# A change to a kernel

A Trainium2 kernel in raw Bass. Each change is traced through the code before it is run; then its result is given, and at the end why.

## The inputs

From the reference program:

~~~python
D_MODEL = 1024
BATCH = 1
SEQ = 256
DEPTH = 2
GRID_W = 64
CTX_LEN = 256
EPS = 1e-6
CONV_DIM = 512
CONV_K = 31
MLSTM_HEADS = 4
MLSTM_DIM = 1024
MLSTM_HEAD_DIM = MLSTM_DIM // MLSTM_HEADS
MLSTM_CHUNK = 64
M_INIT = -1e30
ATTN_HEADS = 8
ATTN_KV_HEADS = 2
ATTN_GROUP = ATTN_HEADS // ATTN_KV_HEADS
ATTN_HEAD_DIM = 64
ATTN_DIM = ATTN_HEADS * ATTN_HEAD_DIM
KV_DIM = ATTN_KV_HEADS * ATTN_HEAD_DIM
Q_BLOCK = 128
ROPE_THETA = 10000.0
D_FF = 2816
FFN_CONV_K = 3
N_BRANCH = 3
IN_SIZES = (2 * CONV_DIM, 3 * MLSTM_DIM, MLSTM_DIM, 4 * MLSTM_HEADS, ATTN_DIM, KV_DIM, KV_DIM, N_BRANCH * D_MODEL)
N_IN = sum(IN_SIZES)
HEAD_DIM = 64
ROT_DIM = HEAD_DIM // 4
ROPE_THETA_2 = 500000.0
DIFF_HEADS = 4
DIFF_VDIM = 2 * HEAD_DIM
SB_HEADS = 8
MOBA_HEADS = 8
MOBA_BLOCK = 256
MOBA_TOPK = 3
MOBA_Q_CHUNK = 64
FFN_DIM = 2816
NORM_EPS = 1e-6
DIFF_QK_W = DIFF_HEADS * 2 * HEAD_DIM
DIFF_W = DIFF_HEADS * DIFF_VDIM
SB_W = SB_HEADS * HEAD_DIM
MOBA_W = MOBA_HEADS * HEAD_DIM
def setup_inputs(seed=0):
    out = dict(first_inputs(seed))
    for name, value in second_inputs(seed + 1).items():
        if name != "x":
            out[name + "_2"] = value
    return out
def setup_inputs(seed=0):
    import zlib
    import numpy as np
    out = dict(_drawn_inputs(seed))
    spreads = {}
    factors = {'norm1_w': 4.37,
     'norm2_w': 4.007,
     'branch_gate_b': 8.0,
     'conv_dw_b': 3.169,
     'conv_ln_w': 6.954,
     'conv_ln_b': 5.573,
     'mlstm_norm_w': 8.0,
     'q_norm_w': 8.0,
     'k_norm_w': 8.0,
     'ffn_conv_b': 3.202,
     'diff_norm_g_2': 16.924,
     'g_ffn1_pre_2': 11.202,
     'g_ffn1_post_2': 22.498,
     'g_mix_post_2': 12.475,
     'g_ffn2_pre_2': 15.287,
     'g_ffn2_post_2': 30.911,
     'lam_q1_2': 2.833,
     'g_mix_pre_2': 3.004}
    for name, (base, spread) in spreads.items():
        noise = np.random.default_rng([zlib.crc32(name.encode()), seed]).standard_normal(out[name].shape)
        drawn = base * np.exp(spread * noise) if base else spread * noise
        out[name] = jnp.asarray(drawn.astype(out[name].dtype))
    for name, factor in factors.items():
        out[name] = (out[name] * factor).astype(out[name].dtype)
    return out
~~~

## The kernel

This version passes the check below. Parts that the changes do not touch are left out, as marked.

~~~python
from contextlib import ExitStack
import numpy as np
import concourse.bass as bass
from concourse import mybir
F32 = mybir.dt.float32
ACT = mybir.ActivationFunctionType
ALU = mybir.AluOpType
AX = mybir.AxisListType
P = 128
D = 1024
KD = D // P
SEQ = 256
# ... lines 13 to 15 left out
DEPTH = 2
# ... lines 17 to 22 left out
HD = 256
QT = NT // P
AH = 8
DH = 64
FF = 2816
FK = FF // P
# ... lines 29 to 33 left out
BIG = 1e30
FLOOR_MAX = 88.0
# ... lines 36 to 41 stand in the diff
TAPS_AT = [[0, 3, 4, 3, 4, 3, 4, 3], [0, 3, 2, 3, 3, 2, 3, 3]]
DIFF_NORM_AT = [10, 12]
RING = 4
FIRST_WEIGHTS = 7
SLOT = 2048
BANKS = 8
SUM_RING = 3
HALF_TILES = [4, 4, 3]
# ... lines 50 to 55 left out
O_AQ = O_G + 4 * HEADS
# ... lines 57 to 81 left out
def constants():
# ... lines 83 to 125 left out
    put("strict", (i[:, None] < i[None, :]).astype(np.float32))
    put("low", np.where(i[:, None] < i[None, :], 0.0, -BIG))
# ... lines 128 to 133 stand in the diff
class Block:
    def __init__(self, slot, n, per, cols):
        self.slot, self.n, self.per, self.cols, self.after = slot, n, per, cols, None
# ... lines 137 to 139 left out
class Pair:
    def __init__(self, units, h, first):
        self.units, self.h, self.wide = units, h, h == 2 * P
# ... lines 143 to 151 left out
        self.opens = {p for i, p in enumerate(order) if all(self.at[o][0] is not self.at[p][0] for o in order[:i])}
# ... lines 153 to 155 left out
    def columns(self, p, n=1):
        a = self.at[p][1] * self.h
        return slice(a, a + n * self.h)
class Plan:
# ... lines 160 to 162 left out
        self.units, self.blocks, self.weights, self.pairs, self.n_chunks = {}, {}, [], {}, 0
        self.per_bank, self.per_slot = [0] * BANKS, [0] * RING
    def take_units(self, name, n):
        out = []
        for _ in range(n):
            b = self.bank_at % BANKS
            out.append(Unit(b, self.bank_uses[b], self.per_bank))
            self.bank_uses[b] += 1
            self.bank_at += 1
        self.units.setdefault(name, []).extend(out)
        return out
# ... lines 174 to 181 left out
    def take_blocks(self, name, dram, n, cols, first=0):
        out = []
        for _ in range(n):
            s = self.slot_at % RING
            out.append(Block(s, self.slot_uses[s], self.per_slot, cols))
            self.slot_uses[s] += 1
            self.slot_at += 1
        self.blocks.setdefault(name, []).extend(out)
        self.weights.append((out, dram, first, cols))
        return out
    def gemm(self, name, dram, n_blocks, cols, n_units, first=0):
        units, blocks = self.take_units(name, n_units), self.take_blocks(name, dram, n_blocks, cols, first)
        for b, block in enumerate(blocks):
            block.after = units[((b + 1) * n_units + n_blocks - 1) // n_blocks - 1]
    def paired_down(self, name, first_chunk):
        for p in range(KD // 2):
            units = self.pair(name, P)
            for c in range(3):
                block = self.take_blocks(name, name, 1, 4 * HALF_TILES[c] * P, 3 * p + c)[0]
                block.after = units[1] if c == 2 else Chunk(1, first_chunk + 2 * p + c)
    def pair(self, name, h, leads=True):
        units = self.take_units(name, 4 if h == 2 * P else 2)
        pairs = self.pairs.setdefault(name, [])
        pairs.append(Pair(units, h, leads and not pairs))
        return units
    def pair_in(self, name, h, j, leads=False):
        units = self.pair(name, h, leads)
        self.take_blocks(name, name, 1, SLOT, j)[0].after = units[2] if h == 2 * P else units[1]
    def paired(self, name, n, h, norm=None):
        for j in range(n):
            self.pair_in(name, h, j, True)
# ... lines 213 to 224 stand in the diff
        if m < 5:
            self.take_at(f"anorm{l}.{m}", 5 + 2 * (m % 2))
# ... lines 227 to 229 left out
    def rows(self, l, c):
        self.gemm(f"rows{l}.{c}", f"ada{l}", 2, SLOT, 1, 2 * c)
    def with_chunks(self, name, dram, n_blocks, cols, per_block, l, chunks):
        for b in range(n_blocks):
            self.gemm(name, dram, 1, cols, per_block, b)
            if b < len(chunks):
                if b:
                    self.take_units(f"columns{l}.{chunks[b - 1]}", 1)
                self.rows(l, chunks[b])
        self.take_units(f"columns{l}.{chunks[-1]}", 1)
def make_plan():
    plan = Plan()
    for l in range(DEPTH):
        full = l < DEPTH - 1
        nq = QT if full else QT // 2
        if l == 0:
            plan.take_units(f"norm1{l}", 1)
            for i, c in enumerate(EARLY):
                plan.rows(l, c)
# ... lines 249 to 258 stand in the diff
            plan.pair_in(f"conv{l}", h, j)
        plan.gemm(f"gate_parts{l}", f"gate{l}", 1, KD * 32, 1)
        plan.bank_at += -plan.bank_at % BANKS
        for j in range(KD // 2):
            plan.pair_in(f"k{l}", 2 * P, j)
            plan.bank_at += 4
            if j == 0:
# ... lines 266 to 273 stand in the diff
            plan.take_units(f"v{l}", 1)
            plan.blocks[f"v{l}"][-1].after = plan.units[f"v{l}"][-1]
        for n in range((HEADS - 1) * QT):
            value_unit(n)
            if n == MEAN_AT:
                plan.take_units(f"lnm{l}", 1)
            if n == VARIANCE_AT:
                plan.take_units(f"lnv{l}", 1)
        plan.take_units(f"gateT{l}", 2)
        for h in range(HEADS):
            plan.take_units(f"qk{l}.{h}", QT)
            plan.take_units(f"A{l}.{h}.0", 1)
            if h >= 2:
                plan.take_units(f"hT{l}.{h - 2}", 2)
            if h in (1, 2):
                value_unit((HEADS - 1) * QT + 2 * h - 1)
            if h:
                plan.take_units(f"pv{l}.{h - 1}.1", nq)
# ... lines 292 to 298 left out
        for n in range(-2, len(jobs)):
# ... lines 300 to 307 left out
            for m, half in gate_parts(l, n):
                if half == 0:
                    if m % 2 == 0:
                        plan.take_blocks(f"gt{l}", f"gt{l}", 1, SLOT, m // 2)
                    plan.take_at(f"gt{l}", 7)
                    plan.blocks[f"gt{l}"][-1].after = plan.units[f"gt{l}"][-1]
# ... lines 314 to 316 left out
        units, blocks = plan.take_units(f"pj{l}", KD), plan.take_blocks(f"pj{l}", f"pj{l}", 2, SLOT)
        blocks[0].after, blocks[1].after = units[3], units[7]
        h = 2 * P if full else P
        for j in range(KD // 2):
            plan.pair_in(f"ga{l}", h, j)
            if j % 2 == 0:
                plan.take_blocks(f"ap{l}", f"ap{l}", 1, SLOT, j // 2)
            plan.take_units(f"ap{l}", 2)
            plan.blocks[f"ap{l}"][-1].after = plan.units[f"ap{l}"][-1]
        for j in range(KD // 2):
# ... lines 327 to 335 stand in the diff
            block = plan.take_blocks(f"dn{l}", f"dn{l}", 1, 4 * HALF_TILES[q % 3] * P, q)[0]
            block.after = (units[2] if full else units[1]) if q % 3 == 2 else plan.chunk()
            if full and q in COLUMNS_AFTER:
                plan.take_units(f"columns{l + 1}.{COLUMNS_AFTER[q]}", 1)
            if full and q < 2 * len(EARLY):
                c = EARLY[q // 2]
                if q % 2 == 0:
                    plan.take_units(f"rows{l + 1}.{c}", 1)
                block = plan.take_blocks(f"rows{l + 1}.{c}", f"ada{l + 1}", 1, SLOT, 2 * c + q % 2)[0]
                block.after = plan.units[f"rows{l + 1}.{c}"][0] if q % 2 else plan.chunk()
    plan.before2 = (list(plan.bank_uses), list(plan.slot_uses))
    plan.bank_at += -plan.bank_at % BANKS
    plan.slot_at += -plan.slot_at % RING
    plan.per_bank, plan.per_slot = [0] * BANKS, [0] * RING
    n_weights = len(plan.weights)
    for f in (1, 2):
        plan.paired(f"f{f}up", FK, P, f"f{f}pre")
# ... lines 353 to 386 left out
        plan.per_bank[b] = plan.bank_uses[b] - plan.before2[0][b]
    for s in range(RING):
        plan.per_slot[s] = plan.slot_uses[s] - plan.before2[1][s]
    plan.weights1, plan.weights2 = plan.weights[:n_weights], plan.weights[n_weights:]
# ... lines 391 to 436 left out
def build(nc, dram, out, plan, weights):
    ctx = ExitStack()
    with ctx:
        def sb(name, cols):
            return ctx.enter_context(nc.sbuf_tensor(name, [P, cols], F32))
        def sem(name):
            return ctx.enter_context(nc.semaphore(name))
# ... lines 444 to 471 left out
        mod = little(DEPTH, 48, 2)
        s1, s2 = little(KD, 2), little(KD, 2)
# ... lines 474 to 484 left out
        def p1(l, name, i=0, n=1):
            o = l * N1 + OFF1[name] + i
            return par[:, o:o + n]
# ... lines 488 to 594 left out
        def emptied(eng, u, l=0):
            eng.wait_ge(bank_free[u.bank], count(u, 0, l) + 1)
# ... lines 597 to 612 left out
        block = ctx.enter_context(nc.Block())
        @block.sync
        def _(sp):
            inputs = [(con[:, 0:NCON_FIRST], dram["con"][:, 0:NCON_FIRST]), (res[:, :, 0:CTX], dram["ctx"]),
                      (res[:, :, X0:NT], dram["x"])]
            def wait_done(b, i=0, i_step=0, l=0):
                if isinstance(b.after, Chunk) and b.after.part == 0:
                    sp.wait_ge(chunk1_done, b.after.n + 1)
                elif isinstance(b.after, Chunk):
                    sp.wait_ge(chunk_done, b.after.n + l * CHUNKS2 + 1)
                else:
                    sp.wait_ge(bank_full[b.after.bank], count(b.after, i, l, i_step) + 1)
# ... lines 625 to 632 left out
            def stream(segments, previous, l=None):
                p = 0
                for blocks, array, first, cols in segments:
# ... lines 636 to 640 left out
                    while j < n:
                        if j == RING and looped:
                            with sp.Fori(0, looped) as i:
                                for r in range(RING):
                                    b = blocks[r]
                                    wait_done(b, i, span(b, blocks[r + RING]), 0 if l is None else l)
# ... lines 647 to 692 left out
        def _(pe):
# ... lines 694 to 760 left out
            def rows(l, c):
                u = plan.units[f"rows{l}.{c}"][0]
                begin(u)
                for half, b in enumerate(plan.blocks[f"rows{l}.{c}"]):
                    landed(b)
                    mm = row_products(u, b, half)
                mm.then_inc(bank_full[u.bank], 1)
# ... lines 768 to 774 left out
            def columns(l, c):
                u = plan.units[f"columns{l}.{c}"][0]
                emptied(pe, plan.units[f"rows{l}.{c}"][0])
                begin(u)
                nc.tensor.transpose(bank[u.bank][:, 0:P], mrow[:, ROW_PLACE[c], :], ident).then_inc(bank_full[u.bank], 1)
            def chunks_after(l, chunks, per):
                def after(m):
                    b = m // per
                    if m % per == per - 1 and b < len(chunks):
                        if b:
                            columns(l, chunks[b - 1])
                        rows(l, chunks[b])
                return after
# ... lines 788 to 853 left out
            def head_norms(l, full):
                def after(m):
# ... lines 856 to 960 left out
            def in_pairs(l, c0):
# ... lines 962 to 966 left out
                def in_pair(name, j, x, midway=None):
                    pair = plan.pairs[name][j]
                    t1, t2, t4, t3 = in_turned(l, pair.wide)
                    act = Halves(hn, lambda k: t1[:, k, :], lambda k: t2[:, k, :], lambda k: t4[:, k, :], 0, KD // 2,
                                 0 if pair.wide else X0, pair.h, lead_wait if x == 0 else lambda what, k: None,
# ... lines 972 to 1008 left out
            def ffn1(l, c0):
# ... lines 1010 to 1016 left out
                base = l * (FK + 3 * KD // 2)
                for j, b in enumerate(plan.blocks[f"up{l}"]):
# ... lines 1019 to 1024 stand in the diff
                    elif what != "b22" and k == 0:
                        pe.wait_ge(turned1_ready, T.next(turned1_ready))
                for q, b in enumerate(plan.blocks[f"dn{l}"]):
# ... lines 1028 to 1031 left out
                    last = seven(b, (base + FK + q) % SUM_RING, plan.pairs[f"dn{l}"][p], n, act, psums_made, psums_used,
                                 c == 0, c == 2)
                    if c < 2:
                        last.then_inc(chunk1_done, 1)
# ... lines 1036 to 1039 left out
            for l in range(DEPTH):
                full = l < DEPTH - 1
                c0 = 0 if full else X0
                if l == 0:
                    pe.wait_ge(inputs_landed, 16 * 3)
                    pe.wait_ge(silu_c, T.next(silu_c))
                    norm_sums(f"norm1{l}", 0, midway=lambda: rows(l, EARLY[0]))
                    for i, c in enumerate(EARLY):
                        if i:
                            rows(l, c)
                        if i in (1, 3):
# ... lines 1051 to 1060 stand in the diff
                product(bank[uk.bank][:, 0:NT], b, 0, hn, 0, NT).then_inc(bank_full[uk.bank], 1)
                begin(uv)
# ... lines 1063 to 1072 left out
                for half in range(2):
                    for x in range(4):
                        k = 4 * half + x
                        mm = nc.tensor.matmul(bank[u.bank][32 * x:32 * x + 32, :], ring_t[:, b.slot * SLOT + 32 * k:b.slot * SLOT + 32 * k + 32],
# ... lines 1077 to 1088 left out
                                     ).then_inc(bank_full[u.bank], 1)
                    at_point(0)
# ... lines 1091 to 1103 stand in the diff
                        if h * QT + t == MEAN_AT:
                            column_sums(f"lnm{l}", ones, [lsq[:, 0, c0:NT]], [[conv_done]])
# ... lines 1106 to 1116 left out
                for m, u in enumerate(plan.units[f"pj{l}"]):
                    b = plan.blocks[f"pj{l}"][m // 4]
                    if m % 4 == 0:
                        landed(b)
# ... lines 1121 to 1127 stand in the diff
                    pe.wait_ge(h2_ready, T.next(h2_ready))
                elif what != "b22" and k == 0:
# ... lines 1130 to 1132 left out
            def ffn(f, l):
                base = (DEPTH + 2 * l + f - 1) * (FK + 3 * KD // 2) + 12 * (l + f - 1)
                for j, b in enumerate(plan.blocks[f"f{f}up"]):
                    act = Halves(hn, lambda k: hn[:, k, 0:P], lambda k: hn[:, 4 + k, 0:P], lambda k: hn[:, k, P:2 * P],
                                 0, KD // 2, X0, P, up_wait if j == 0 else lambda what, k: None)
                    seven(b, (base + j) % SUM_RING, plan.pairs[f"f{f}up"][j], KD // 2, act, sums_made, sums_used, True, True, l)
# ... lines 1139 to 1145 left out
                for q, b in enumerate(plan.blocks[f"f{f}dn"]):
# ... lines 1147 to 1151 left out
                    last = seven(b, (base + FK + q) % SUM_RING, plan.pairs[f"f{f}dn"][p], n, act, sums_made, sums_used,
                                 c == 0, c == 2, l)
                    if c < 2:
                        last.then_inc(chunk_done, 1)
# ... lines 1156 to 1284 left out
        def _(act):
# ... lines 1286 to 1295 left out
            def step(ins):
                ins.then_inc(act_step, 1)
                return A.sent(act_step)
            def own(n):
                act.wait_ge(act_step, A.at(act_step, n))
# ... lines 1301 to 1306 left out
            def squares(src, c0, wait, ready):
                for k in range(KD):
# ... lines 1309 to 1318 stand in the diff
                        act.wait_ge(mod_ready, A.next(mod_ready))
                    act.wait_ge(scaled, A.next(scaled))
                    for half, (a, b) in enumerate(((0, CTX), (X0, NT))):
                        if a < c0:
                            continue
                        ins = a_(hn[:, k, a:b], hn[:, k, a:b], ACT.Identity, bias=mod[:, l, m + k, 1 - half:2 - half])
# ... lines 1325 to 1344 left out
            def mlstm(l, full):
# ... lines 1346 to 1361 left out
                def head_rms(h):
                    emptied(act, plan.units[f"pv{l}.{h}.1"][-1])
                    for t in range(t_first, QT):
                        last = step(a_(rstd[:, 0:HD], hacc[:, h % 2, t, :], ACT.Square, accum_out=ssq[:, h % 2, t:t + 1]))
                        own(last)
                    last = step(a_(hr[:, h % 2, t_first:QT], ssq[:, h % 2, t_first:QT], ACT.Ln, bias=eps, scale=1.0 / HD))
# ... lines 1368 to 1419 left out
            def conv_norm(l, c0, n):
# ... lines 1421 to 1427 left out
                if n == VARIANCE_AT + 2:
                    for m in range(CK):
                        act.wait_ge(lnz_ready, A.next(lnz_ready))
                        x = cacc[:, m, c0:NT]
                        a_(x, x, ACT.Silu, bias=p1(l, "clb", m)).then_inc(conv_h, 1)
            def rows(l, c):
                u = plan.units[f"rows{l}.{c}"][0]
                full_bank(u)
                a_(mrow[:, ROW_PLACE[c], :], bank[u.bank][:, 0:P], ACT.Copy).then_inc(bank_free[u.bank], 1)
            def columns(l, c):
                u = plan.units[f"columns{l}.{c}"][0]
# ... lines 1439 to 1450 stand in the diff
            a_(silu_cc[:, :, 0:2], cc, ACT.Silu).then_inc(silu_c, 1)
# ... lines 1452 to 1454 left out
            for i, c in enumerate(EARLY):
                rows(0, c)
# ... lines 1457 to 1462 left out
            for l in range(DEPTH):
# ... lines 1464 to 1470 stand in the diff
                    full_bank(u)
                    if x >= 2:
                        emptied(act, pairs[x - 2].unit(1))
# ... lines 1474 to 1479 stand in the diff
                            a_(qa[:, 2 * j + i, c0:NT], in_mix(l, j)[:, i * w:(i + 1) * w], ACT.Copy).then_inc(aq_copied, 1)
# ... lines 1481 to 1498 left out
                a_(gbuf[:, 0, :], bank[u.bank][:, :], ACT.Identity, bias=p1(l, "gb")).then_inc(bank_free[u.bank], 1)
                for j in range(KD // 2):
# ... lines 1501 to 1508 left out
                    if j == 0:
                        act.wait_ge(gate_abs, A.next(gate_abs))
                        last = step(a_(gbuf[:, 1, :], gbuf[:, 1, :], ACT.Exp, scale=-1.0))
                        own(last)
                        a_(gbuf[:, 1, :], gbuf[:, 1, :], ACT.Ln, bias=one).then_inc(gate_ln, 1)
                A.next(aqn_ready)
# ... lines 1515 to 1522 stand in the diff
                    x = o_of(l)[0][:, 2 * j:2 * j + 2, :]
                    a_(x, x, ACT.Sigmoid).then_inc(osig_ready, 1)
                for j in range(4):
# ... lines 1526 to 1533 stand in the diff
                for n in range((HEADS - 1) * QT):
# ... lines 1535 to 1540 left out
                for m in range(KD):
                    x = gates1[:, m, c0:NT]
                    a_(x, x, ACT.Sigmoid, bias=p1(l, "bgb", m)).then_inc(gates1_ready, 1)
                def branch_gate(j):
                    x = IN_PAIRS + j if j < 4 else IN_PAIRS + 2 * j - 4
                    emptied(act, pairs[x].unit(4))
                    for i in range(2):
                        e = branch_mix(l, j % 2)[:, i * w:(i + 1) * w]
                        ins = a_(e, e, ACT.Sigmoid, bias=p1(l, "bgb", KD + 2 * j + i))
# ... lines 1550 to 1561 left out
                for j in range(4):
                    in_product(IN_PAIRS + 12 + j)
# ... lines 1564 to 1570 stand in the diff
                    full_bank(u)
                    if p >= 2:
# ... lines 1573 to 1575 left out
                    act.wait_ge(taps_done, A.next(taps_done, 2))
                    a_(fsil[:, j % 2, 0:w], cv[:, (2 * j + 1) % 4, 0:w], ACT.Silu).then_inc(silu_ready, 1)
# ... lines 1578 to 1584 stand in the diff
                    emptied(act, pairs[j].unit(4))
                    for n in (2 * j, 2 * j + 1):
                        a_(cv[:, n % 4, 0:w], mix1[:, j % 2, (n % 2) * w:(n % 2 + 1) * w], ACT.Identity, bias=p1(l, "fcb", n),
                           scale=p1(l, "fcw", 3 * n + 1)).then_inc(cv_mid, 1)
                swish(FK - 1)
                A.next(hid_ready, 2)
                pairs = plan.pairs[f"dn{l}"]
                if full:
                    table(EXP_LN)
                    for q in range(3 * KD // 2):
# ... lines 1595 to 1598 left out
                        if q < 2 * len(EARLY) and q % 2:
                            rows(l + 1, EARLY[q // 2])
# ... lines 1601 to 1611 left out
            def layer2(l):
# ... lines 1613 to 1635 left out
                def up(name):
# ... lines 1637 to 1684 left out
                def exps(n):
# ... lines 1686 to 1690 left out
                    else:
                        act.wait_ge(amax_ready, A.next(amax_ready))
                        last = step(a_(au2[:, n % 2, :], au2[:, n % 2, :], ACT.Exp, scale=-1.0))
# ... lines 1694 to 1737 left out
        def _(dve):
# ... lines 1739 to 1742 left out
            def step(ins):
                ins.then_inc(dve_step, 1)
                return V.sent(dve_step)
            def own(n):
                dve.wait_ge(dve_step, V.at(dve_step, n))
            def summed(k, c0):
# ... lines 1749 to 1751 left out
                if k:
                    ins = v.tensor_tensor(hn[:, 0, c0:NT], hn[:, 0, c0:NT], hn[:, k, c0:NT], ALU.add)
# ... lines 1754 to 1760 left out
            def norm1(l, c0, gain, after_half=None, modulate=None):
                dve.wait_ge(rstd_ready, V.next(rstd_ready))
                for k in range(KD):
                    if k % 4 == 0 and modulate:
                        modulate(k // 4)
                    if k == KD - 2 and after_half:
                        after_half()
                    for half, (a, b) in enumerate(((0, CTX), (X0, NT))):
                        if a < c0:
                            continue
                        ins = v.scalar_tensor_tensor(hn[:, k, a:b], res[:, k, a:b], gain[:, k, 1 - half:2 - half],
                                                     rstd[:, a:b], ALU.mult, ALU.mult)
                        if half == 0:
                            step(ins)
                    ins.then_inc(scaled, 1)
# ... lines 1776 to 1807 left out
            def mlstm(l, full):
# ... lines 1809 to 1812 left out
                def weights_of(h, d):
# ... lines 1814 to 1819 left out
                    def arg(x):
                        j, t0, m, mc = ps[x]
                        dst = warg[:, (args[0] + x) % 2, 0:m * P]
                        ins = v.scalar_tensor_tensor(dst, bank[u.bank][:, t0 * P - c0:(t0 + m) * P - c0],
# ... lines 1824 to 1826 left out
                    def weigh(x):
                        j, t0, m, _ = ps[x]
                        dve.wait_ge(w_exp, V.next(w_exp))
                        ins = v.tensor_tensor(pw[d][:, cols[x]:cols[x] + m * P], warg[:, (args[0] + x) % 2, 0:m * P],
# ... lines 1831 to 1846 left out
                def collect(h, d):
                    row = 32 * d + h
                    units = plan.units[f"pv{l}.{h}.{d}"]
                    for n, u in enumerate(units):
                        t = t_first + n
                        full_bank(u)
                        last = step(v.tensor_scalar(den[:, d, h % 2, t:t + 1], bank[u.bank][:, HD:HD + 1], -1.0,
                                                    emT[:, t * P + row:t * P + row + 1], ALU.mult, ALU.max))
                    own(last)
                    for n, u in enumerate(units):
                        x = den[:, d, h % 2, t_first + n:t_first + n + 1]
                        last = step(v.tensor_tensor(x, x, bank[u.bank][:, HD:HD + 1], ALU.max))
# ... lines 1859 to 1923 left out
            def attention1(l, finish_last_head, gate_last_head):
                scale = DH ** -0.5
                jobs = attention_jobs(l)
                def maxima(n):
                    _, keys, _, _ = jobs[n]
                    for q, u in enumerate(plan.units[f"as{l}.{n}"]):
                        full_bank(u)
                        last = step(v.tensor_reduce(nmax[:, n % 4, q:q + 1], bank[u.bank][:, 0:keys], AX.X, ALU.max,
# ... lines 1932 to 1979 left out
            def merge(l, c0, w, pairs, in_last):
# ... lines 1981 to 2027 left out
                for p in range(KD // 2):
# ... lines 2029 to 2036 left out
                    for i in range(2):
                        m = 2 * p + i
                        for a in range(c0, NT, SEQ):
                            ins = v.scalar_tensor_tensor(res[:, m, a:a + SEQ], e[:, i * w + a - c0:i * w + a - c0 + SEQ],
# ... lines 2041 to 2054 left out
            def conv_taps(l, c0, n):
                seg = slice(0, 2) if c0 == 0 else slice(1, 2)
                for k in range(taps_made[l], min(TAPS, taps_made[l] + n)):
                    for m in range(CK):
# ... lines 2059 to 2063 left out
                        else:
                            own(tap_step[m])
                            ins = v.scalar_tensor_tensor(dst, src, wk, dst, ALU.mult, ALU.add)
                            tap_step[m] = step(ins)
                taps_made[l] = min(TAPS, taps_made[l] + n)
            def modulation(l, part, m0, n, norm_w, sc, s_):
                bias = p1(l, "ada_b", m0, n).unsqueeze(2).to_broadcast([P, n, 2])
                own(step(v.tensor_tensor(mod[:, l, m0:m0 + n, :], part, bias, ALU.add)))
                w8 = p1(l, norm_w, 0, KD).unsqueeze(2).to_broadcast([P, KD, 2])
                v.scalar_tensor_tensor(s_, mod[:, l, sc:sc + KD, :], 1.0, w8, ALU.add, ALU.mult
                                       ).then_inc(mod_ready, 1)
                V.sent(mod_ready)
                dve.wait_ge(mod_ready, V.at(mod_ready, V.made["mod_ready"]))
# ... lines 2077 to 2084 left out
            def sums_of(l, x):
# ... lines 2086 to 2089 left out
                else:
                    dve.wait_ge(psums_used, DEPTH * (FK + 3 * KD // 2) - SUM_RING + at_ + 1)
                dve.wait_ge(slot_landed[b.slot], (count(b, 0, l) + 1) * 16)
                a11, a12, a21, a22 = (ring_t[:, b.slot * SLOT + q * n * P:b.slot * SLOT + (q + 1) * n * P] for q in range(4))
                s1, s2, s4 = (wsum[:, (DEPTH * (FK + 3 * KD // 2) + at_) % SUM_RING, i, 0:n * P] for i in range(3))
# ... lines 2095 to 2099 left out
                v.tensor_tensor(s2, s1, a11, ALU.subtract).then_inc(sums_made, 1)
                dve.wait_ge(sums_made, V.at(sums_made, V.sent(sums_made)))
                v.tensor_tensor(s4, a12, s2, ALU.subtract).then_inc(sums_made, 1)
                V.sent(sums_made)
            def halves1(src, k0, n, c0, h, sums_, made, each, part=0, t3=None):
# ... lines 2105 to 2112 left out
                if part in (0, 2):
# ... lines 2114 to 2118 left out
                    v.tensor_tensor(t3 if t3 is not None else b12, b22, b12, ALU.subtract).then_inc(turned1_ready, 1)
# ... lines 2120 to 2163 left out
            def mix_first(pair, dst, first):
# ... lines 2165 to 2168 left out
                ins = v.tensor_tensor(seg[:, 0:2], bank[u.bank][:, pair.columns(2, 2)].rearrange("p (s c) -> p s c", c=h),
# ... lines 2170 to 2177 left out
                v.tensor_tensor(seg[:, 2], bank[u.bank][:, pair.columns(7)], seg[:, 1], ALU.add).then_inc(bank_free[u.bank], 1)
            def mix_last(pair, dst):
# ... lines 2180 to 2183 left out
                ins = v.tensor_tensor(seg[:, 1:4:2], seg[:, 1:3],
# ... lines 2185 to 2194 left out
            def first_modulation(l, half):
                emptied(dve, plan.units[f"columns{l}.{EARLY[2 * half + 1]}"][0])
                for m in (4 * half, KD + 4 * half):
                    bias = p1(l, "ada_b", m, 4).unsqueeze(2).to_broadcast([P, 4, 2])
                    last = step(v.tensor_tensor(mod[:, l, m:m + 4, :], mod[:, l, m:m + 4, :], bias, ALU.add))
# ... lines 2200 to 2212 left out
            for l in range(DEPTH):
# ... lines 2214 to 2290 left out
                        in_last(first + j, dst)
                v.memset(vaug[:, :, :, HD:HD + 1].rearrange("p t h o -> p (t h) o"), 1.0).then_inc(v_room, 1)
# ... lines 2293 to 2300 stand in the diff
                halves1(hn, 0, KD // 2, c0, h, triple(turned_t, 0, KD // 2, h), h_ready, KD // 2, 2)
                def segs(a):
                    return a.rearrange("p (s t) -> p s t", t=SEQ)
                def taps(j):
                    for tap in (0, 2):
                        for n in (2 * j, 2 * j + 1):
# ... lines 2307 to 2312 left out
                            ins = v.scalar_tensor_tensor(dst[:, :, a], src[:, :, b], p1(l, "fcw", 3 * n + tap),
# ... lines 2314 to 2329 left out
                pairs = plan.pairs[f"up{l}"]
                for j in range(FK):
# ... lines 2332 to 2338 left out
                        product_of(j - 1)
# ... lines 2340 to 2345 stand in the diff
                        first_modulation(l + 1, 1)
                    if not full:
                        for c in range(3):
                            if 3 * p + c + 2 < 3 * KD // 2:
                                sums1(FK + 3 * p + c + 2)
# ... lines 2351 to 2356 left out
                    for i in range(2):
                        m = 2 * p + i
                        for a in range(c0, NT, SEQ):
                            ins = v.scalar_tensor_tensor(res[:, m, a:a + SEQ], mix1[:, p % 2, i * w + a - c0:i * w + a - c0 + SEQ],
                                                         mod[:, l, 40 + m, 0:1] if a else mod[:, l, 40 + m, 1:2],
# ... lines 2362 to 2376 left out
            def layer2(l):
                X = slice(X0, NT)
                hn_halves = (hn, 0, KD // 2, X0, hn[:, 0:4, 0:P], hn[:, 4:8, 0:P], hn[:, 0:4, P:2 * P])
                def pre(t3=None):
# ... lines 2381 to 2385 left out
                    for p in range(KD // 2):
                        dve.wait_ge(pre_sq, V.next(pre_sq))
                        if p:
                            if p > 1:
                                own(last)
                            ins = v.tensor_tensor(sq2[:, 0:2, :], sq2[:, 0:2, :], sq2[:, 2 * p:2 * p + 2, :], ALU.add)
                            if p < KD // 2 - 1:
                                last = step(ins)
# ... lines 2394 to 2409 left out
                def halves(src, k0, n, c0, t1, t2, t4, made, upto, part=0, t3=None):
# ... lines 2411 to 2416 left out
                    if part in (0, 2):
# ... lines 2418 to 2420 left out
                        v.tensor_tensor(t3 if t3 is not None else b12, b22, b12, ALU.subtract).then_inc(turned_ready, 1)
# ... lines 2422 to 2425 left out
                def mix_y(j, y, dst):
# ... lines 2427 to 2429 left out
                    v.tensor_tensor(seg[:, 0:2], bank[y.bank][:, P:3 * P].rearrange("p (s c) -> p s c", c=P),
                                    one2[:, j % 2, :].unsqueeze(1).to_broadcast([P, 2, P]), ALU.add).then_inc(mix_step, 1)
# ... lines 2432 to 2442 left out
                def post_pairs(f):
                    name, base = f"f{f}dn", (f - 1) * FFN2 + FK
                    units = plan.units[name]
                    for p in range(KD // 2):
# ... lines 2447 to 2455 left out
                        if p >= 2:
# ... lines 2457 to 2459 left out
                            ins = v.tensor_tensor(hn[:, 0:2, X], hn[:, 0:2, X], hn[:, 2 * p - 2:2 * p, X], ALU.add)
# ... lines 2461 to 2472 left out
                def rescaled(norm_follows):
# ... lines 2474 to 2479 left out
                    for k in range(0, KD, 2):
                        last = step(v.tensor_tensor(yb[:, k:k + 2, :], yb[:, k:k + 2, :],
# ... lines 2482 to 2487 left out
                def up(name):
# ... lines 2489 to 2509 left out
                last = step(v.tensor_scalar(hpost[:, 0:KD], p2(l, "f1post", 0, KD), 0.5, None, ALU.mult))
                last = step(v.tensor_scalar(hpost[:, KD:2 * KD], p2(l, "f2post", 0, KD), 0.5, None, ALU.mult))
# ... lines 2512 to 2522 left out
                for j in range(12):
# ... lines 2524 to 2541 left out
                    else:
                        emptied(dve, units[2 * j + 1], l)
                        last = step(times_rstd(qk2[:, 2 * j:2 * j + 2, :]))
                own(last)
                own(tables)
                for i in range(2):
                    dve.wait_ge(swap_landed[i], 16 * 6 * (l + 1))
                    for x in range(4):
# ... lines 2550 to 2552 left out
                        last = step(v.tensor_tensor(q, q, cos, ALU.mult))
# ... lines 2554 to 2574 left out
                def finish(n):
                    if n < 16:
                        dve.wait_ge(aexp_ready, V.next(aexp_ready, 2))
                        r = asum[:, n % 4, :]
                        last = step(v.reciprocal(r, r))
# ... lines 2580 to 2584 left out
                        if n < 8:
                            own(step(v.tensor_scalar(r, r, lam, None, ALU.mult)))
                            for q, t in enumerate(tiles_):
                                last = step(v.tensor_scalar(x[:, t], x[:, t], r[:, q:q + 1], None, ALU.mult))
                            own(last)
                            y, r0 = pr2[:, (n - 1) % 4, :], asum[:, (n - 1) % 4, :]
                            for q, t in enumerate(tiles_):
                                ins = v.scalar_tensor_tensor(x[:, t], y[:, t], r0[:, q:q + 1], x[:, t], ALU.mult, ALU.add)
# ... lines 2593 to 2658 left out
        def _(pool):
            G = Tally()
            g = nc.gpsimd
            paired = [(b, KD // 2) for b in plan.blocks["up0"]]
            paired += [(b, HALF_TILES[c % 3]) for c, b in enumerate(plan.blocks["dn0"])]
            for x, (b, n) in enumerate(paired):
# ... lines 2665 to 2668 left out
                s1, s2, s4 = (wsum[:, x % SUM_RING, i, 0:n * P] for i in range(3))
# ... lines 2670 to 2674 left out
                g.tensor_tensor(s2, s1, a11, ALU.subtract).then_inc(psums_made, 1)
                pool.wait_ge(psums_made, G.sent(psums_made))
                g.tensor_tensor(s4, a12, s2, ALU.subtract).then_inc(psums_made, 1)
# ... lines 2678 to 2696 left out
def columns(v):
    return np.asarray(v).reshape(-1, P).T
def feature_major(x):
    return np.ascontiguousarray(np.asarray(x).T.reshape(KD, P, -1).transpose(1, 0, 2))
def layouts(inp):
# ... lines 2702 to 2709 left out
    for l in range(DEPTH):
        def p1(name, a):
            put(l * N1 + OFF1[name], a)
# ... lines 2713 to 2723 left out
        pair = interleaved(f["ffn_conv_w"][l][:, :FF], f["ffn_conv_w"][l][:, FF:])
# ... lines 2725 to 2737 left out
        aq = win[:, O_AQ:O_AQ + AH * DH].reshape(D, AH, DH)[:, head_order].reshape(D, AH * DH)
# ... lines 2739 to 2798 left out
~~~

## The check

Each version is built for the chip and then run in the instruction-level simulator with its race detector on. The run must end, and the outputs must be finite and agree with the reference within bounds. A version can fail by a data race, a semaphore race, a deadlock, NaN or inf, wrong values, a read of memory that it has not written, or a refusal by the build. The simulator fills memory that was never written with NaN and refuses most reads of bytes that still belong to an earlier tile. The race detector takes semaphore waits and drains, with what follows from them, as order. Queue order serves between TensorE's matmuls and transposes, except in the row-tile case below; on another engine it does not order a compute instruction's write after an earlier compute instruction's read, whatever the distance. It also counts as data races, when nothing orders them, two engines on one PSUM bank and 32-partition quadrant, reads included; two matmuls from different row tiles of one tiling mode into one bank and quadrant; and two Pool instructions in which different Q7 cores both read or both write the same 16 partitions, the cores being counted from each operand's start partition. A wait on an engine's compute instruction covers its earlier compute instructions. Most reads of SBUF or PSUM bytes last written under another tensor's name are refused, padding included.

## Change 1, to the kernel above

~~~diff
--- before.py
+++ after.py
@@ -36,6 +36,7 @@
 LAMBDA_INIT = [0.8 - 0.6 * float(np.exp(-0.3 * l)) for l in range(DEPTH)]
 EARLY, LATE = [2, 0, 3, 1], [4, 5, 6, 7, 8, 9, 10, 11]
 ROW_PLACE = {c: i % 2 for i, c in enumerate(EARLY + LATE)}
+JOINT1, JOINT2 = LATE[0:2], LATE[6:8]
 COLUMNS_AFTER = {2: EARLY[0], 4: EARLY[1], 6: EARLY[2], 9: EARLY[3]}
 GATES_BEFORE, GATES_FIRST, GATE_ORDER = 2, -2, [0, 2, 1]
 MEAN_AT, VARIANCE_AT = 7, 9
@@ -128,6 +129,9 @@
     put("eps", np.full((P, 1), EPS))
     put("one", np.ones((P, 1)))
     return c
+def with_queries(l):
+    return [None, None] + LATE[2:4] if l else LATE[0:4]
+WITH_OUTPUT_GATES = LATE[4:6] + [None, None]
 class Unit:
     def __init__(self, bank, n, per):
         self.bank, self.n, self.per = bank, n, per
@@ -213,12 +217,25 @@
             if norm and j == 0:
                 self.take_units(norm, 1)
     def paired_with_chunks(self, name, l, h, chunks):
+        last = None
         for j in range(4):
             self.pair_in(name, h, j)
-            if j:
-                self.take_units(f"columns{l}.{chunks[j - 1]}", 1)
-            self.rows(l, chunks[j])
-        self.take_units(f"columns{l}.{chunks[-1]}", 1)
+            if last is not None:
+                self.take_units(f"columns{l}.{last}", 1)
+            last = chunks[j]
+            if last is not None:
+                self.rows(l, last)
+        if last is not None:
+            self.take_units(f"columns{l}.{last}", 1)
+    def joint(self, norm, l, chunks, name, h):
+        block = self.take_blocks(name, name, 1, SLOT, 0)[0]
+        self.rows(l, chunks[0])
+        self.take_units(norm, 1)
+        self.take_units(f"columns{l}.{chunks[0]}", 1)
+        self.rows(l, chunks[1])
+        units = self.pair(name, h, True)
+        block.after = units[2] if h == 2 * P else units[1]
+        self.take_units(f"columns{l}.{chunks[1]}", 1)
     def head_norm_units(self, l, m):
         if 1 <= m <= 5:
             self.take_at(f"arot{l}.{m - 1}", 4 + 2 * (m % 2))
@@ -249,10 +266,10 @@
                 if i in (1, 3):
                     plan.take_units(f"columns{l}.{EARLY[i - 1]}", 1)
                     plan.take_units(f"columns{l}.{c}", 1)
-        else:
-            plan.take_units(f"norm1{l}", 1)
         h = 2 * P if full else P
-        for j in range(2):
+        if l:
+            plan.joint(f"norm1{l}", l, JOINT1, f"aq{l}", h)
+        for j in range(1 if l else 0, 2):
             plan.pair_in(f"aq{l}", h, j, True)
         plan.gemm(f"akv{l}", f"akv{l}", 1, SLOT, 2)
         for j in range(CK):
@@ -266,8 +283,8 @@
                 plan.take_at(f"gate{l}", 4)
             for m in (2 * j, 2 * j + 1):
                 plan.head_norm_units(l, m)
-        plan.paired_with_chunks(f"q{l}", l, h, LATE[0:4])
-        plan.paired_with_chunks(f"o{l}", l, h, LATE[4:8])
+        plan.paired_with_chunks(f"q{l}", l, h, with_queries(l))
+        plan.paired_with_chunks(f"o{l}", l, h, WITH_OUTPUT_GATES)
         def value_unit(n):
             if n % QT == 0:
                 plan.take_blocks(f"v{l}", f"v{l}", 1, SLOT, n // QT)
@@ -327,9 +344,10 @@
             plan.pair_in(f"gm{l}", h, j)
             plan.pair_in(f"mp{l}", h, j)
         plan.paired(f"wo{l}", KD // 2, h)
-        plan.take_units(f"norm2{l}", 1)
         h = 2 * P if full else P
-        plan.paired(f"up{l}", FK, h)
+        plan.joint(f"norm2{l}", l, JOINT2, f"up{l}", h)
+        for j in range(1, FK):
+            plan.pair_in(f"up{l}", h, j)
         for q in range(3 * KD // 2):
             if q % 3 == 0:
                 units = plan.pair(f"dn{l}", h)
@@ -1019,6 +1037,8 @@
                     act = Halves(hn, lambda k: t1[:, k, :], lambda k: t2[:, k, :], lambda k: t4[:, k, :],
                                  0, KD // 2, c0, h, up_wait if j == 0 else lambda what, k: None)
                     seven(b, (base + j) % SUM_RING, plan.pairs[f"up{l}"][j], KD // 2, act, psums_made, psums_used, True, True)
+                    if j == 0:
+                        columns(l, JOINT2[1])
                 def down_wait(what, k):
                     if what in ("b11", "b21"):
                         pe.wait_ge(hid_ready, T.next(hid_ready))
@@ -1051,10 +1071,15 @@
                             columns(l, EARLY[i - 1])
                             columns(l, c)
                 else:
+                    rows(l, JOINT1[0])
                     norm_sum(f"norm1{l}", 0)
+                    columns(l, JOINT1[0])
+                    rows(l, JOINT1[1])
                 in_pair = in_pairs(l, c0)
                 for j in range(2):
                     in_pair(f"aq{l}", j, j)
+                    if l and j == 0:
+                        columns(l, JOINT1[1])
                 (uk, uv), b = plan.units[f"akv{l}"], plan.blocks[f"akv{l}"][0]
                 landed(b)
                 begin(uk)
@@ -1091,13 +1116,17 @@
                 for j in range(KD // 2):
                     in_pair(f"k{l}", j, 6 + j, place_gates if j == 0 else lambda: at_point(2 * j))
                     at_point(2 * j + 1)
-                for first, name, chunks in ((10, f"q{l}", LATE[0:4]), (14, f"o{l}", LATE[4:8])):
+                for first, name, chunks in ((10, f"q{l}", with_queries(l)), (14, f"o{l}", WITH_OUTPUT_GATES)):
+                    last = None
                     for j in range(4):
                         in_pair(name, j, first + j)
-                        if j:
-                            columns(l, chunks[j - 1])
-                        rows(l, chunks[j])
-                    columns(l, chunks[-1])
+                        if last is not None:
+                            columns(l, last)
+                        last = chunks[j]
+                        if last is not None:
+                            rows(l, last)
+                    if last is not None:
+                        columns(l, last)
                 for h in range(HEADS - 1):
                     for t in range(QT):
                         value_tile(l, h, t)
@@ -1121,7 +1150,10 @@
                     begin(u)
                     product(bank[u.bank][:, 0:NT - c0], b, 4 * (m % 4), cacc, c0, NT, CK).then_inc(bank_full[u.bank], 1)
                 merge1(l, c0, in_pair)
+                rows(l, JOINT2[0])
                 norm_sum(f"norm2{l}", c0)
+                columns(l, JOINT2[0])
+                rows(l, JOINT2[1])
                 ffn1(l, c0)
             def up_wait(what, k):
                 if what in ("b11", "b21"):
@@ -1309,10 +1341,14 @@
                     wait(k)
                     a_(hn[:, k, c0:NT], src(k), ACT.Square).then_inc(ready, 1)
                     A.sent(ready)
-            def norm1(name, m, l, c0):
+            def norm1(name, m, l, c0, chunks):
                 if name:
+                    rows(l, chunks[0])
                     rstd_of(plan.units[name][0], NT - c0, D, rstd[:, c0:NT], rstd_ready)
+                    columns(l, chunks[0])
                 shifts(m, l, c0, 4 if name is None else 0, KD)
+                if name:
+                    rows(l, chunks[1])
             def shifts(m, l, c0, first, last):
                 for k in range(first, last):
                     if k == 0 or m == 0 and k == KD // 2:
@@ -1439,12 +1475,11 @@
                 full_bank(u)
                 a_(mod[:, l, 4 * c:4 * c + 4, :], bank[u.bank][:, 0:P].rearrange("p (m c) -> p m c", c=32)[:, :, 0:2], ACT.Copy
                    ).then_inc(bank_free[u.bank], 1)
-            def chunks_after(l, chunks, m, per):
-                b = m // per
-                if m % per == per - 1 and b < len(chunks):
-                    if b:
-                        columns(l, chunks[b - 1])
-                    rows(l, chunks[b])
+            def chunk_step(l, chunks, j):
+                if j and chunks[j - 1] is not None:
+                    columns(l, chunks[j - 1])
+                if j < 4 and chunks[j] is not None:
+                    rows(l, chunks[j])
             act.wait_ge(conditions_landed, 16)
             table(SILU)
             act.wait_ge(cc_cleared, A.next(cc_cleared))
@@ -1464,7 +1499,7 @@
                 full = l < DEPTH - 1
                 c0 = 0 if full else X0
                 w = NT - c0
-                norm1(f"norm1{l}" if l else None, 0, l, 0)
+                norm1(f"norm1{l}" if l else None, 0, l, 0, JOINT1)
                 pairs = in_order(l)
                 def in_product(x):
                     u = pairs[x].unit(1)
@@ -1474,6 +1509,8 @@
                     a_(in_one[:, x % 2, 0:pairs[x].h], bank[u.bank][:, pairs[x].columns(1)], ACT.Copy).then_inc(one1_copied, 1)
                 for j in range(2):
                     in_product(j)
+                    if l and j == 0:
+                        columns(l, JOINT1[1])
                     if not full:
                         emptied(act, pairs[j].unit(4))
                         for i in range(2):
@@ -1515,8 +1552,8 @@
                 A.next(ars_used, 5)
                 for j in range(4):
                     in_product(10 + j)
-                    chunks_after(l, LATE[0:4], 2 * j + 1, 2)
-                columns(l, LATE[3])
+                    chunk_step(l, with_queries(l), j)
+                chunk_step(l, with_queries(l), 4)
                 table(SIGMOID)
                 def out_gate(j):
                     emptied(act, pairs[14 + j].unit(4))
@@ -1526,8 +1563,8 @@
                     in_product(14 + j)
                     if j:
                         out_gate(j - 1)
-                    chunks_after(l, LATE[4:8], 2 * j + 1, 2)
-                columns(l, LATE[7])
+                    chunk_step(l, WITH_OUTPUT_GATES, j)
+                chunk_step(l, WITH_OUTPUT_GATES, 4)
                 out_gate(3)
                 table(EXP_LN)
                 act.wait_ge(v_room, A.next(v_room))
@@ -1564,7 +1601,7 @@
                     if j:
                         out_squares(l, c0, j - 1)
                 out_squares(l, c0, 3)
-                norm1(f"norm2{l}", 24, l, c0)
+                norm1(f"norm2{l}", 24, l, c0, JOINT2)
                 table(SILU)
                 def first_product(pairs, p):
                     u = pairs[p].unit(1)
@@ -1578,7 +1615,9 @@
                 pairs = plan.pairs[f"up{l}"]
                 for j in range(FK):
                     first_product(pairs, j)
-                    if j:
+                    if j == 0:
+                        columns(l, JOINT2[1])
+                    else:
                         swish(j - 1)
                     if j >= 2:
                         act.wait_ge(hid_ready, A.next(hid_ready))
@@ -2293,8 +2332,8 @@
                 conv_taps(l, c0, TAPS)
                 conv_norm(l, c0)
                 dve.wait_ge(osig_ready, V.next(osig_ready, 4))
-                emptied(dve, plan.units[f"columns{l}.{LATE[-1]}"][0])
-                modulation(l, mod[:, l, 16:48, :], 16, 32, "n2w", 32, s2)
+                emptied(dve, plan.units[f"columns{l}.{LATE[5]}"][0])
+                modulation(l, mod[:, l, 16:40, :], 16, 24, "n2w", 32, s2)
                 attention1(l, *mlstm(l, full))
                 merge(l, c0, w, pairs, in_last)
                 norm1(l, c0, s2, lambda: halves1(hn, 0, KD // 2, c0, h, triple(turned_t, 0, KD // 2, h), h_ready, KD // 2, 1))
@@ -2340,6 +2379,9 @@
                 taps(FK - 1)
                 product_of(FK - 1)
                 pairs = plan.pairs[f"dn{l}"]
+                emptied(dve, plan.units[f"columns{l}.{JOINT2[1]}"][0])
+                own(step(v.tensor_tensor(mod[:, l, 40:48, :], mod[:, l, 40:48, :],
+                                         p1(l, "ada_b", 40, 8).unsqueeze(2).to_broadcast([P, 8, 2]), ALU.add)))
                 for p in range(KD // 2):
                     if full and p == KD // 2 - 1:
                         first_modulation(l + 1, 0)
~~~

### Trace

1. The hunks in order.
   - Constants: `JOINT1 = LATE[0:2]` = [4, 5] and `JOINT2 = LATE[6:8]` = [10, 11].
   - Chunk lists: `with_queries(0)` = [4, 5, 6, 7], `with_queries(1)` = [None, None, 6, 7], `WITH_OUTPUT_GATES` = [8, 9, None, None].
   - Plan: `paired_with_chunks` skips None. The new `joint` takes ring blocks and bank units. It serves `aq1` with `norm11`, and `up{l}` with `norm2{l}`.
   - TensorE: `rows`/`columns` are placed around the norm sums and after pair 0 of `aq1` and `up{l}`. The q/o loop skips None.
   - ScalarE: `norm1` takes `chunks`, `chunk_step` replaces `chunks_after`, and `columns` follows the first product.
   - VectorE: `modulation` covers 24 columns of `mod` instead of 32. A separate bias add on `mod[:, l, 40:48, :]` comes before the down projection.
   - Touched: `mrow`, `mod`, `ring_t` slots, PSUM banks, `bank_full`, `bank_free`, `slot_landed`.

2. Chunk coverage. `columns` writes `mod[:, l, 4 * c:4 * c + 4, :]`. Layer 0 handles 4 to 7 with q, 8 and 9 with o, and 10 and 11 at the second norm. Layer 1 handles 4 and 5 at the first norm, 6 and 7 with q, and the rest as in layer 0. Each chunk of `LATE` therefore occurs once per layer.

3. Does the o loop issue the same sequence everywhere?
   - Plan: pair 0, rows 8, pair 1, columns 8, rows 9, pair 2, columns 9, pair 3. After pair 2 `last` becomes None, so the closing `if` takes nothing.
   - TensorE has the same control flow.
   - ScalarE `chunk_step`: j=0 rows 8; j=1 columns 8 and rows 9; j=2 columns 9; j=3 and j=4 nothing.
   - For q in layer 1: j=2 rows 6, j=3 columns 6 and rows 7, then columns 7 at step 4.
   The three orders agree.

4. Is `mrow` overwritten too early? `ROW_PLACE` alternates: 8 goes to 0, 9 to 1, 10 to 0, 11 to 1. ScalarE writes place 0 for chunk 10 in `rows`. Its own `columns(l, 8)` came earlier and did `full_bank(u)` on the transpose that read place 0. That wait orders the write after the read. In the other direction, TensorE `columns` does `emptied(pe, plan.units[f"rows{l}.{c}"][0])` before transposing. This closes.

5. Are the `mod` values ready for the shorter `modulation`? It now adds bias to columns 16 to 39, which are chunks 4 to 9. It waits for `emptied` on `columns{l}.{LATE[5]}`, and `LATE[5]` is 9. ScalarE issues 4 to 8 before 9, and a wait on an engine's compute instruction covers its earlier compute instructions. `sc` = 32 reads 32 to 39, inside the range, and the shift reads 24 to 31. Both `part` and `bias` are [P, 24, 2].

6. Columns 40 to 47 are read as `mod[:, l, 40 + m, ...]` in the down loop. The new add waits for `columns{l}.{JOINT2[1]}`, chunk 11, and is followed by `own(step(...))`. The operands are SBUF fp32 with shape [P, 8, 2], legal on VectorE. Each column gets the bias once, because `modulation` stops at 39. This closes.

7. Bank units in `joint`: rows c0, norm, columns c0, rows c1, pair, columns c1. TensorE at the second norm runs `rows(l, JOINT2[0])`, `norm_sum`, `columns(l, JOINT2[0])`, `rows(l, JOINT2[1])`, then `ffn1`, whose j=0 `seven` is followed by `columns(l, JOINT2[1])`. This is the same order. ScalarE drains rows c0, rstd, columns c0, shifts, rows c1, first product, columns c1. The bank order is consistent.

8. Ring blocks in `joint`, counted by hand. `self.take_blocks(name, name, 1, SLOT, 0)[0]` takes one block first. Each `self.rows` is `self.gemm(f"rows{l}.{c}", f"ada{l}", 2, SLOT, 1, 2 * c)`, which takes two. `take_blocks` assigns `s = self.slot_at % RING` and advances `slot_at` by one, with `RING = 4`. With up block 0 in slot s:
   - up block 0: slot s
   - rows 10, half 0: s+1
   - rows 10, half 1: s+2
   - rows 11, half 0: s+3
   - rows 11, half 1: s+4, which is slot s again modulo 4.
   Five blocks lie between the start of `joint` and its pair, and there are four slots.

9. Who frees slot s for the fifth block? `joint` sets `block.after = units[2] if h == 2 * P else units[1]`, a unit of up pair 0. The sync engine's `wait_done(b)` for such a block is `sp.wait_ge(bank_full[b.after.bank], count(...) + 1)`. In `stream` the loop printed calls it on `blocks[r]`, paired with `blocks[r + RING]`. So the DMA of rows 11 half 1 waits until TensorE has finished that unit of up pair 0. The straight-line part of `stream` is among the lines left out. Without a wait there, the load would overwrite up block 0 before its product.

10. When does TensorE produce that unit? Its order after `merge1` is `rows(l, JOINT2[0])`, `norm_sum`, `columns(l, JOINT2[0])`, `rows(l, JOINT2[1])`, `ffn1(l, c0)`. Pair 0 is inside `ffn1`. `rows` loops `for half, b in enumerate(plan.blocks[...])` and calls `landed(b)` for both halves before its last product increments `bank_full`. For half 1 this needs the load of the fifth block.

11. Could `landed` be met by an older load of slot s? The fifth block's use number is one above up block 0's, because `Block(s, self.slot_uses[s], ...)` increments each time. The printed form of this wait, on VectorE, is `slot_landed[b.slot], (count(b, 0, l) + 1) * 16`, so only the fifth block's own DMA reaches the value. The body of `landed` on TensorE is left out, but a lower count would read up weights as adaLN rows.

12. Could another engine complete the unit of pair 0? Only TensorE's matmuls in `seven` fill those banks, and TensorE runs its program in order: the Trainium skill says MATMULs start and complete in program order, with only weight loads pulled ahead. A blocked wait in `rows` keeps `seven` from being reached. Cycle: TensorE waits for the fifth load, the sync engine waits for `bank_full` of up pair 0, and that needs TensorE past `rows`.

13. Did the old order have this cycle? There, `paired_with_chunks` takes one pair block, whose pair runs before the two rows blocks are needed. Up block 0 likewise had its product right after the norm. No block was needed four or more slots ahead of an unconsumed one. The new order is what creates the cycle.

14. Where is it met first? Layer 0 does not use `JOINT1`: `if l:` guards the `aq` joint. The first `joint` reached is `norm20` with `up0`, wide, `after = units[2]`. Layer 1's `aq1` repeats the same five-block pattern.

15. Weighing: the chunk lists, `mrow`, `mod` and bank orders hold by steps 2 to 7. The ring count of step 8 with the waits of steps 9 and 10 gives a cycle on every schedule, since no timing frees slot s sooner. Nothing found before `norm20` fails. The forecast is a deadlock in layer 0's second norm, between the sync engine and TensorE, with the other engines stalled behind them.

Verdict before the run: it deadlocks (chance of passing: 4 in 100).

### Result

The version deadlocked.

~~~text
DeadlockException: Deadlock detected!
simulate(): machine quiescent with 58 timeline(s) still parked — deadlock:
  core 0 I-16151: parked on SemWait { wait: SyncWait { sync_type: semaphore, id: 109, ant_name: Some("bank1_full"), wait_mode: sem_ge_imm, wait_value: Some(44), wait_reg: None }, receive_overhead_ns: 8 }
  core 0 I-199: parked on SemWait { wait: SyncWait { sync_type: semaphore, id: 112, ant_name: Some("bank4_full"), wait_mode: sem_ge_imm, wait_value: Some(50), wait_reg: None }, receive_overhead_ns: 0 }
  core 0 I-20375: parked on SemWait { wait: SyncWait { sync_type: semaphore, id: 198, ant_name: Some("one1_copied"), wait_mode: sem_ge_imm, wait_value: Some(35), wait_reg: None }, receive_overhead_ns: 11 }
  core 0 I-27699: parked on SemWait { wait: SyncWait { sync_type: semaphore, id: 105, ant_name: Some("slot1_landed"), wait_mode: sem_ge_imm, wait_value: Some(304), wait_reg: None }, receive_overhead_ns: 35 }
[cut]
~~~

## Trying a fix

Steps 8 to 12 found it. In the cut message, slot1_landed 304 is load 19 of slot 1; bank4_full 50, two banks past bank1_full 44, fits `units[2]`; one1_copied 35 fits `up0`, after 34 pairs. Taking the pair block after the first rows makes reuse depend on rows, in both joints.

~~~diff
--- before.py
+++ after.py
@@ -229,6 +229,6 @@
             self.take_units(f"columns{l}.{last}", 1)
     def joint(self, norm, l, chunks, name, h):
+        self.rows(l, chunks[0])
         block = self.take_blocks(name, name, 1, SLOT, 0)[0]
-        self.rows(l, chunks[0])
         self.take_units(norm, 1)
         self.take_units(f"columns{l}.{chunks[0]}", 1)
~~~

The fifth block now reuses the slot of the first rows half 0, whose `after` is that rows unit, finished before the norm sum. The pair block stays resident, and the next pair block takes the slot of the other half. Bank order and block totals stay. The risk is a left-out weight-sum wait that expects the pair block while an earlier pair is still open, since it now loads two places later; a second hidden fault is also possible. Chance of passing: 82 in 100.

The patched version passed the check.

The run confirms that both call sites of `joint`, reached three times in all (`norm20`, `norm11` and `norm21`), now finish; the patched version was not run on a chip. The patch cures the fault at both call sites by one moved line, adds no wait, and gives up only the pair block's earlier place in the load order. The try's "two banks past bank1_full" is false: bank 4 is three past bank 1, and `units[2]` fits only if the pair starts at bank 2. Its count of 34 pairs rests partly on left-out lines.

## Why change 1 failed

The rule comes from the code: a ring slot is reloaded only after the consumer named in its block's `after`, so no load needed before that consumer may take the same slot. Before the change each pair ran right after its block was taken, ahead of the rows blocks that followed. These are real semaphore waits on in-order instruction streams, so a chip would hang too (not run there).

The trace in hindsight. The trace's forecast of a deadlock was right, and step 8 decided it; steps 9 to 12 closed the cycle. Steps 9 and 11 rested on left-out parts, the straight-line part of `stream` and the body of `landed`. The message does not name `norm20`, where step 14 puts the stall. The patched version keeps the chunk lists, the `mod` split and the bank orders of steps 2 to 7, and it passes, which settles those in the simulator.

To carry over. When work is moved between the allocation of a ring block and its first use, count the blocks taken from that one to the last one needed before its consumer runs; more than the ring holds is a cycle if the reload waits for that consumer.
